# A change to a kernel

A Trainium2 kernel in raw Bass. Each change is traced through the code before it is run; then its result is given, and at the end why.

## The inputs

From the reference program:

~~~python
D_MODEL = 1024
BATCH = 1
SEQ = 256
DEPTH = 2
HEAD_DIM = 64
ROPE_THETA = 10000.0
LN_EPS = 1e-5
A_HEADS = 8
IDX_HEADS = 8
IDX_DIM = 32
DSA_TOPK = 256
DSA_QBLOCK = 128
B_HEADS = 8
B_GROUPS = ((128, 1), (512, 4), (2048, 16))
B_QBLOCK = 128
C_HEADS = 8
MOBA_BLOCK = 256
MOBA_TOPK = 3
MOBA_QCHUNK = 32
N_EXPERTS = 64
N_GROUPS = 8
TOPK_GROUPS = 4
TOP_K = 8
EXPERT_DIM = 256
SHARED_DIM = 256
ROUTED_SCALE = 2.5
ALPHA = (2 * DEPTH) ** 0.25
BETA = (8 * DEPTH) ** -0.25
IN_WIDTHS = (A_HEADS * HEAD_DIM, HEAD_DIM, HEAD_DIM, IDX_HEADS * IDX_DIM, IDX_DIM, IDX_HEADS,
             B_HEADS * HEAD_DIM, B_HEADS * HEAD_DIM, B_HEADS * HEAD_DIM,
             C_HEADS * HEAD_DIM, C_HEADS * HEAD_DIM, C_HEADS * HEAD_DIM,
             D_MODEL, D_MODEL, D_MODEL)
IN_WIDTH = sum(IN_WIDTHS)
kernel_name = 'hybrid_dsa_dilated_moba_moe_block'
F32 = jnp.float32
_drawn_inputs = setup_inputs
def setup_inputs(seed: int = 0) -> dict:
    key = jax.random.key(seed)
    ks = jax.random.split(key, 24)
    D, L = D_MODEL, DEPTH
    nrm = lambda k, shape, s: jax.random.normal(k, shape, F32) * s
    return {
        'x': nrm(ks[0], (BATCH, SEQ, D), 1.0),
        'c': nrm(ks[1], (BATCH, D), 1.0),
        'ada_w': nrm(ks[2], (L, D, 6 * D), 0.1 * D ** -0.5),
        'ada_b': nrm(ks[3], (L, 6 * D), 0.01),
        'w_in': nrm(ks[4], (L, D, IN_WIDTH), D ** -0.5),
        'ik_norm_g': 1.0 + nrm(ks[5], (L, IDX_DIM), 0.02),
        'ik_norm_b': nrm(ks[6], (L, IDX_DIM), 0.02),
        'w_br_a': nrm(ks[7], (L, A_HEADS * HEAD_DIM, D), (A_HEADS * HEAD_DIM) ** -0.5),
        'w_br_b': nrm(ks[8], (L, B_HEADS * HEAD_DIM, D), (B_HEADS * HEAD_DIM) ** -0.5),
        'w_br_c': nrm(ks[9], (L, C_HEADS * HEAD_DIM, D), (C_HEADS * HEAD_DIM) ** -0.5),
        'w_out': nrm(ks[10], (L, D, D), BETA * D ** -0.5),
        'ln1_g': 1.0 + nrm(ks[11], (L, D), 0.02),
        'ln1_b': nrm(ks[12], (L, D), 0.02),
        'w_router': nrm(ks[13], (L, D, N_EXPERTS), D ** -0.5),
        'router_bias': nrm(ks[14], (L, N_EXPERTS), 0.01),
        'w_gate': nrm(ks[15], (L, N_EXPERTS, D, EXPERT_DIM), D ** -0.5),
        'w_up': nrm(ks[16], (L, N_EXPERTS, D, EXPERT_DIM), D ** -0.5),
        'w_down': nrm(ks[17], (L, N_EXPERTS, EXPERT_DIM, D), BETA * EXPERT_DIM ** -0.5),
        'ws_gate': nrm(ks[18], (L, D, SHARED_DIM), D ** -0.5),
        'ws_up': nrm(ks[19], (L, D, SHARED_DIM), D ** -0.5),
        'ws_down': nrm(ks[20], (L, SHARED_DIM, D), BETA * SHARED_DIM ** -0.5),
        'ln2_g': 1.0 + nrm(ks[21], (L, D), 0.02),
        'ln2_b': nrm(ks[22], (L, D), 0.02),
    }
def setup_inputs(seed=0):
    import zlib
    import numpy as np
    out = dict(_drawn_inputs(seed))
    spreads = {}
    factors = {}
    for name, (base, spread) in spreads.items():
        noise = np.random.default_rng([zlib.crc32(name.encode()), seed]).standard_normal(out[name].shape)
        drawn = base * np.exp(spread * noise) if base else spread * noise
        out[name] = __import__('jax').numpy.asarray(drawn.astype(out[name].dtype))
    for name, factor in factors.items():
        out[name] = (out[name] * factor).astype(out[name].dtype)
    return out
~~~

## The kernel

This version passes the check below. Parts that the changes do not touch are left out, as marked.

~~~python
from contextlib import ExitStack
# ... lines 2 to 7 stand in the diff
P = 128
NEG = -1.0e30
SELECTED = -5.0e29
LIMIT = 64
def build(nc, x, cT, ada_w, adaT_b, ada_b, w_in, ik_gb, w_br_a, w_br_b, w_br_c, w_out, ln_gb,
          w_router, router_bias, w_gate, w_up, w_down, ws_gate, ws_up, ws_down,
          ident_c, perm_c, rope_c, ropei_tok_c, mask_c, before_c, slot_c, out):
    L, D, WIN = w_in.shape
    S = x.shape[0]
    E, F = w_gate.shape[1], w_gate.shape[3]
    DH, IH, ID = 64, 8, 32
    KD = D // P
    KF = F // P
    NT = S // P
    SC = 512
# ... lines 23 to 29 left out
    KALL = sum(KEYS)
    A_Q, A_SMALL, B_Q, B_K, B_V, C_Q, C_K, C_V, G_A = 0, 512, 936, 1448, 1960, 2472, 2984, 3496, 4008
# ... lines 32 to 46 stand in the diff
    NP = E // 2
    with ExitStack() as ctx:
        def sb(name, shape, dt=F32):
            return ctx.enter_context(nc.sbuf_tensor(name, shape, dt))
# ... lines 51 to 61 stand in the diff
        ropei_tok = sb("ropei_tok", [P, 2, NT, ID // 2])
        masks = sb("masks", [P, 3, KALL])
# ... lines 64 to 76 stand in the diff
        esum = sb("esum", [P, 4, NT])
        rden = sb("rden", [P, 4, NT])
# ... lines 79 to 90 stand in the diff
        def part(*shape):
# ... lines 92 to 107 left out
        oT = [part(4, S) for _ in range(3)]
# ... lines 109 to 114 left out
        lg = yacc[:].rearrange("p t d -> p (t d)")[:, 0:4 * KALL].rearrange("p (a n) -> p a n", a=4)
        pT = part(2, KALL)
# ... lines 117 to 132 stand in the diff
        ki_done = sb("ki_done", [P, 1])
# ... lines 134 to 143 left out
            (rbias[:].rearrange("p l e -> p (l e)"), router_bias.rearrange("l e -> (l e)").partition_broadcast(P)),
# ... lines 145 to 151 stand in the diff
        wd_free = sem("wd_free")
# ... lines 153 to 156 left out
        acc_ready = sem("acc_ready")
        mod_done = sem("mod_done")
        mod_read = sem("mod_read")
        xT_done = sem("xT_done")
        uT_ready = sem("uT_ready")
# ... lines 162 to 181 left out
        gb_done = sem("gb_done")
        eg_ready = sem("eg_ready")
        merged_done = sem("merged_done")
# ... lines 185 to 187 left out
        norm_done = sem("norm_done")
        router_done = sem("router_done")
# ... lines 190 to 193 left out
        sh_down = sem("sh_down")
# ... lines 195 to 197 left out
        def per_layer(name):
            return [sem(f"{name}{l}") for l in range(L)]
# ... lines 200 to 210 stand in the diff
        pool_chain = sem("pool_chain")
        out_stored = sem("out_stored")
        class Chain:
            def __init__(self, eng, s):
                self.eng, self.s, self.n, self.turn = eng, s, 0, 0
            def __call__(self, ins):
# ... lines 217 to 236 stand in the diff
                    sp.wait_ge(acc_ready, N_ADA * l + j + 1)
                elif kind in rope_at:
# ... lines 239 to 262 stand in the diff
                elif kind in WIN_AT or kind == "gate":
                    c0 = WIN_AT[kind] if kind in WIN_AT else G_A + j * SC
                    w = SMALL if kind == "small" else SC
# ... lines 266 to 274 stand in the diff
                elif kind == "ln":
# ... lines 276 to 287 stand in the diff
                for m, w in enumerate((w_gate, w_up)):
                    sp.dma_start(experts[:, slot, :, m, :],
                                 w[l, bass.ds(e0, 2)].rearrange("e (p k) c -> p e (k c)", k=KD)).then_inc(gu_landed[slot], 16)
                if used is not None:
                    sp.wait_ge(wd_free, used)
# ... lines 293 to 308 stand in the diff
            sp.wait_ge(norm_done, 2 * L)
            sp.dma_start(out.rearrange("(t p) d -> p t d", p=P), xs[:]).then_inc(out_stored, 16)
            sp.wait_ge(out_stored, 16)
        @block.gpsimd
        def _(pool):
# ... lines 314 to 327 left out
        def _(pe):
            mm = nc.tensor.matmul
# ... lines 330 to 336 left out
            def contract(dst, lhs, rhs, n):
# ... lines 338 to 357 stand in the diff
                    pe.wait_ge(rope_done, NROPE * l + r - 1)
# ... lines 359 to 365 stand in the diff
                    for b in range(blocks):
                        if r >= 2:
                            pe.wait_ge(raw_ready, NROPE * l + r - 1)
                        if name == "small" and b == 0:
                            for h in range(2):
                                ins = contract(pb[64 * h:64 * h + 64, r % 2, 0:S], lambda k: w[:, k, 0:DH],
                                               lambda k: uT[:, k, :], KD)
                        else:
# ... lines 374 to 381 stand in the diff
                        for t in range(NT):
# ... lines 383 to 385 left out
                            if g == 0:
                                contract(pb[:, 4 + t, 0:DH], lhs, lambda k: w[:, k, DH:2 * DH], KD)
                                ins = contract(pb[:, 4 + t, DH:DH + ID + IH], lhs, lambda k: w[:, k, 384:384 + ID + IH], KD)
# ... lines 389 to 397 stand in the diff
                pe.wait_ge(kiT_ready, l + 1)
                pe.wait_ge(rope_done, NROPE * (l + 1))
# ... lines 400 to 409 left out
            ORDER = [(br, h) for br in (1, 2, 0) for h in range(8)]
# ... lines 411 to 437 left out
            def attention(l):
                for i in range(HC + 3):
# ... lines 440 to 443 left out
                    if 3 <= i:
# ... lines 445 to 465 stand in the diff
                    for t in range(NT):
# ... lines 467 to 474 stand in the diff
                ins.then_inc(router_done, 1)
# ... lines 476 to 508 left out
            def compact(l):
                for k in range(KD):
                    for t in range(NT):
# ... lines 512 to 525 stand in the diff
                    pe.wait_ge(xg0_ready[l], n)
                    pe.wait_ge(gu_landed[slot], landed)
# ... lines 528 to 534 left out
                def turn(n, read):
# ... lines 536 to 554 stand in the diff
                    pe.wait_ge(hgT_ready[l], n)
                    pe.wait_ge(wd_landed[slot], landed)
                    for half in range(2):
                        pe.wait_ge((xg0_ready, xg1_ready)[half][l], bank_read)
# ... lines 559 to 584 left out
            for l in range(L):
                pe.wait_ge(consts_landed, 16 * N_CONSTS)
# ... lines 587 to 596 stand in the diff
                branches(l)
                mix_out(l)
                pe.wait_ge(norm_done, 2 * l + 1)
                transpose_x(2 * l + 1)
                router(l)
                wait_item(pe, l, ("sh_gu", 0))
                w = ring_ap(l, ("sh_gu", 0))
# ... lines 604 to 609 stand in the diff
                crowded = pe.value_load(flag[0:1, 0:1], min_val=0, max_val=1)
# ... lines 611 to 615 left out
        def _(act):
            def cp(dst, src):
                return nc.scalar.copy(dst, src)
# ... lines 619 to 622 left out
            def rotary(l, r):
                act.wait_ge(proj_done, NROPE * l + r + 1)
                if r >= 2:
                    act.wait_ge(rope_done, NROPE * l + r - 1)
                cp(raw[:, r % 2, :], pb[:, r % 2, 0:S]).then_inc(raw_ready, 1)
# ... lines 628 to 647 left out
            def heads_out(l, hp):
                act.wait_ge(pv_done, HC * l + 2 * hp + 2)
                br = (1, 2, 0)[hp // 4]
                cp(oT[br][:, hp % 4, :], pb[:, 4 + hp % 2, 0:S]).then_inc(o_read, 1)
            def all_tokens(l):
                with act.Fori(0, E // 4) as i:
                    for e in range(4):
# ... lines 655 to 657 left out
                        nc.scalar.activation(eh[:], pb[:, 0, :], ACT.Exp, scale=-1.0).then_inc(a_exp[l], 1)
                        if e % 2:
# ... lines 660 to 667 stand in the diff
                def step(i, q, last=False):
                    n = i * 2 + (q + 1)
                    act.wait_ge(gu_free, i * 2 + (NP * l + q + 1))
                    nc.scalar.activation(sig, pb[:, 2, 0:F], ACT.Exp, scale=-1.0).then_inc(sig_ready[l], 1)
                    if not last:
# ... lines 673 to 681 stand in the diff
# ... lines 682 to 685 left out
            for l in range(L):
# ... lines 687 to 695 left out
                for t in range(NT):
                    for h in range(IH):
# ... lines 698 to 700 left out
                        nc.scalar.activation(relu[:, i % 2, 0:KEYS[t]], pb[:, 4 + i % 2, 0:KEYS[t]], ACT.Relu,
                                             scale=float(ID) ** -0.5).then_inc(relu_ready, 1)
# ... lines 703 to 710 left out
                for j in range(NGB):
# ... lines 712 to 718 stand in the diff
                act.wait_ge(sh_gu_done, l + 1)
                nc.scalar.activation(eh[:], pb[:, 0, :], ACT.Exp, scale=-1.0).then_inc(sh_exp, 1)
# ... lines 721 to 727 left out
        def _(dve):
# ... lines 729 to 736 left out
            def mod_evacuate(l, j):
                dve.wait_ge(mod_done, N_ADA * l + j + 1)
# ... lines 739 to 776 stand in the diff
            def rotary(l, r):
                q = 2 if r in (5, 6) else 0
                dve.wait_ge(raw_ready, NROPE * l + r + 1)
                if r:
                    dve.wait_ge(rope_done, NROPE * l + r)
                v.tensor_tensor(ropetmp[:, 0, :], raw[:, r % 2, :], rope[:, q, :], ALU.mult)
                dve.wait_ge(perm_done, NROPE * l + r + 1)
                link(v.tensor_tensor(ropetmp[:, 1, :], pb[:, 2 + r % 2, 0:S], rope[:, q + 1, :], ALU.mult))
                v.tensor_tensor(ROPE_DST[r], ropetmp[:, 0, :], ropetmp[:, 1, :], ALU.add).then_inc(rope_done, 1)
# ... lines 786 to 859 left out
            def sigmoid_den(a, link=link):
                link(v.tensor_scalar(a, a, 1.0, None, ALU.add))
                link(v.reciprocal(a, a))
            def merge(l):
# ... lines 864 to 876 stand in the diff
                for t, half in PARTS:
# ... lines 878 to 957 left out
            def all_tokens(l):
# ... lines 959 to 977 left out
                for t, half in PARTS:
                    o = slice(half * 512, half * 512 + 512)
                    ins = v.tensor_tensor(yacc[:, t, o], yacc[:, t, o], g_bc[:, 1, o], ALU.mult)
# ... lines 981 to 989 stand in the diff
# ... lines 990 to 1005 left out
                def step(i, q, turn=0):
# ... lines 1007 to 1010 left out
                    v.tensor_tensor(h_tok, sig, pb[:, 2, F:2 * F], ALU.mult).then_inc(h_tok_ready[l], 1)
                    if turn < NP - 1:
# ... lines 1013 to 1022 stand in the diff
# ... lines 1023 to 1034 left out
                for t, half in PARTS:
                    o = slice(half * 512, half * 512 + 512)
# ... lines 1037 to 1049 stand in the diff
                        logits(l, i)
# ... lines 1051 to 1070 left out
    P, NEG = 128, np.float32(-1.0e30)
    NT = S // P
# ... lines 1073 to 1095 left out
        count = np.zeros(d.shape, np.int64)
# ... lines 1097 to 1103 left out
def kernel(**inputs):
# ... lines 1105 to 1109 left out
    L, D, KD = g["w_in"].shape[0], g["w_in"].shape[1], 8
# ... lines 1111 to 1126 left out
    for name, a in arrays.items():
        a = _np.ascontiguousarray(a)
        given[f"in_{name}"] = a
        args.append(nc.dram_tensor(f"in_{name}", a.shape, _mybir.dt.from_np(a.dtype), kind="ExternalInput").ap())
# ... lines 1131 to 1134 left out
~~~

## The check

Each version is built for the chip and then run in the instruction-level simulator with its race detector on. The run must end, and the outputs must be finite and agree with the reference within bounds. A version can fail by a data race, a semaphore race, a deadlock, NaN or inf, wrong values, a read of memory that it has not written, or a refusal by the build. The simulator fills memory that was never written with NaN and refuses most reads of bytes that still belong to an earlier tile.

## Change 1, to the kernel above

~~~diff
--- before.py
+++ after.py
@@ -2,6 +2,7 @@
 import concourse.bass as bass
 from concourse import mybir
 F32 = mybir.dt.float32
+F32R = mybir.dt.float32r
 ALU = mybir.AluOpType
 ACT = mybir.ActivationFunctionType
 AX = mybir.AxisListType
@@ -32,15 +33,31 @@
     SMALL = B_Q - A_SMALL
     assert WIN == G_A + 3 * D and D == 1024 and NT == 2 and F == 256
     N_ADA = 6 * D // SC
-    RING = 3
-    items = [("ada", j) for j in range(N_ADA)]
-    items += [("qa", 0), ("small", 0), ("qb", 0), ("kb", 0), ("vb", 0), ("qc", 0), ("kc", 0), ("vc", 0)]
-    for br in range(3):
-        items += [("gate", 2 * br), ("br", br), ("gate", 2 * br + 1)]
-    items += [("wout", 0), ("wout", 1), ("ln", 0), ("sh_gu", 0), ("sh_d", 0), ("ln", 1)]
-    NI = len(items)
-    WAVES = {it: n for n, it in enumerate(items)}
-    DMAS_OF = {"sh_gu": 2, "sh_d": 2, "ln": 2}
+    items = [(0, "ada", j) for j in range(4)]
+    for l in range(L):
+        for n, name in enumerate(("qa", "small", "qb", "kb", "vb", "qc", "kc", "vc")):
+            items += [(l, name, 0), (l, "ada", 4 + n)]
+        for n in range(6):
+            items += [(l, "gate", n), (l, "br", n)]
+            if l < L - 1 and n in (1, 2, 3, 4):
+                items.append((l + 1, "ada", n - 1))
+        items += [(l, "wout", 0), (l, "wout", 1), (l, "ln", 0), (l, "router", 0), (l, "sh_gu", 0), (l, "sh_d", 0),
+                  (l, "ln", 1), (l, "scratch", 0)]
+    UNITS, UNIT = 6, KD * F
+    ONE_UNIT = ("br", "ln", "router", "sh_d", "scratch")
+    N_DMAS = {"sh_gu": 2, "ln": 2, "scratch": 0}
+    start, landed, before_in = {}, {}, {}
+    owner, count, pos = [None] * UNITS, [0] * UNITS, 0
+    for it in items:
+        size = 1 if it[1] in ONE_UNIT else 2
+        pos = {("wout", 0): 0, ("ln", 1): 4}.get(it[1:], pos if pos + size <= UNITS else 0)
+        start[it] = pos
+        before_in[it] = {owner[u] for u in range(pos, pos + size)} - {None}
+        for u in range(pos, pos + size):
+            owner[u] = it
+        count[pos] += 16 * N_DMAS.get(it[1], 1)
+        landed[it] = count[pos]
+        pos = (pos + size) % UNITS
     WIN_AT = {"qa": A_Q, "small": A_SMALL, "qb": B_Q, "kb": B_K, "vb": B_V, "qc": C_Q, "kc": C_K, "vc": C_V}
     NROPE, NTOK, NIDX, NGB = 23, 6, NT * IH, 3 * KD
     CAP = 64
@@ -51,11 +68,23 @@
         def sem(name):
             return ctx.enter_context(nc.semaphore(name))
         pb = ctx.enter_context(nc.psum_tensor("pb", [P, 8, 512], F32))
-        ring = sb("ring", [P, RING, KD * SC])
+        ring = sb("ring", [P, UNITS * UNIT])
         experts = sb("experts", [P, 2, 2, 3, KD * F])
         xs = sb("xs", [P, NT, D])
-        uT = sb("uT", [P, KD, S])
-        yacc = sb("yacc", [P, NT, D])
+        with ExitStack() as shared:
+            def fp32(name, shape):
+                return shared.enter_context(nc.sbuf_tensor(name, shape, F32))
+            uT = fp32("uT", [P, KD, S])
+            acc = fp32("acc", [P, 2, SC])
+            yacc = fp32("yacc", [P, NT, D])
+            hbuf = fp32("hbuf", [P, 4 * S])
+            eh = fp32("eh", [P, KF * S])
+            sg = fp32("sg", [P, 2, S])
+        u_half = sb("u_half", [P, 2, NT, KD, P], F32R)
+        y_half = sb("y_half", [P, 2, D], F32R)
+        choose = sb("choose", [P, NT, P], F32R)
+        unchoose = sb("unchoose", [P, 2, S], F32R)
+        weigh = sb("weigh", [P, NT, P])
         ident = sb("ident", [P, P])
         perm = sb("perm", [P, 2, P])
         rope = sb("rope", [P, 4, S])
@@ -64,13 +93,11 @@
         CAUSAL, DILATED, INDEXED = 0, 1, 2
         ones = sb("ones", [P, P])
         g_bc = sb("g_bc", [P, 2, D])
-        modT = sb("modT", [P, 4, KD])
+        modT = sb("modT", [P, L, 4, KD])
         adaT_bias = sb("adaT_bias", [P, L, 4, KD])
         ikgb = sb("ikgb", [P, L, 2, ID])
         rbias = sb("rbias", [P, L, E])
         silu_c = sb("silu_c", [P, 3, KD])
-        acc = sb("acc", [P, 2, SC])
-        sg = sb("sg", [P, 2, S])
         small = sb("small", [P, 64])
         stats = sb("stats", [P, 4, 6])
         negmax = sb("negmax", [P, 4, NT])
@@ -79,12 +106,11 @@
         gates = sb("gates", [P, NT, E])
         rt = sb("rt", [P, 5, NT, E])
         top8 = sb("top8", [P, NT, 8, 8])
-        hbuf = sb("hbuf", [P, 4 * S])
+        gate_of = sb("gate_of", [P, 1])
         before = sb("before", [P, P])
         slots = sb("slots", [P, CAP])
         place = sb("place", [P, NT, E])
         flag = sb("flag", [P, 1], mybir.dt.int32)
-        eh = sb("eh", [P, KF * S])
         powc = sb("powc", [P, 2])
         lend = experts[:, 1].rearrange("p e m n -> p (e m n)")
         at = [0]
@@ -117,16 +143,6 @@
         raw = eh[:].rearrange("p (a n) -> p a n", a=2)
         ropetmp = hbuf[:, 512:1024].rearrange("p (a n) -> p a n", a=2)
         hT = hbuf[:, 0:KF * S].rearrange("p (k n) -> p k n", k=KF)
-        u_tok = uT[:].rearrange("p k n -> p (k n)").rearrange("p (t k c) -> p t k c", t=NT, k=KD)
-        yflat = yacc[:].rearrange("p t d -> p (t d)")
-        xg = yflat[:, 0:D].rearrange("p (k s) -> p k s", k=KD)
-        ysb = yflat[:, D:2 * D]
-        h_tok = hbuf[:, 0:F]
-        hgT = hbuf[:, F:2 * F].rearrange("p (k s) -> p k s", k=KF)
-        choose = hbuf[:, 2 * F:3 * F].rearrange("p (t s) -> p t s", t=NT)
-        weigh = hbuf[:, 3 * F:4 * F].rearrange("p (t s) -> p t s", t=NT)
-        weighT = eh[:].rearrange("p (a n) -> p a n", a=2)
-        sig = sg[:, 0, :]
         ki_rows = sb("ki_rows", [P, NT, ID + IH])
         ki_tmp = sb("ki_tmp", [P, NT, ID])
         ki_prod = sb("ki_prod", [P, 4, NT, ID // 2])
@@ -145,7 +161,7 @@
         ]
         N_CONSTS = len(CONST_LOADS)
         consts_landed = sem("consts_landed")
-        ring_landed = [sem(f"ring_landed{i}") for i in range(RING)]
+        ring_landed = [sem(f"ring_landed{u}") for u in range(UNITS)]
         gu_landed = [sem(f"gu_landed{i}") for i in range(2)]
         wd_landed = [sem(f"wd_landed{i}") for i in range(2)]
         gu_free = sem("gu_free")
@@ -200,11 +216,12 @@
         a_gu, a_exp, a_h, a_down, a_yacc, a_chain = (per_layer(n) for n in (
             "all_gu", "all_exp", "all_h", "all_down", "all_yacc", "all_chain"))
         utok_done, utok_ready = per_layer("utok_done"), per_layer("utok_ready")
+        utok_hi = per_layer("utok_hi")
         choose_ready, weigh_ready = per_layer("choose_ready"), per_layer("weigh_ready")
         xg_done, xg0_ready, xg1_ready = per_layer("xg_done"), per_layer("xg0_ready"), per_layer("xg1_ready")
         sig_ready, h_tok_ready = per_layer("sig_ready"), per_layer("h_tok_ready")
-        turned, hgT_ready, weighT_ready = per_layer("turned"), per_layer("hgT_ready"), per_layer("weighT_ready")
-        y0_done, y0_read, y1_read = per_layer("y0_done"), per_layer("y0_read"), per_layer("y1_read")
+        turned, hgT_ready, unchoose_ready = per_layer("turned"), per_layer("hgT_ready"), per_layer("unchoose_ready")
+        y0_done, y_hi, y_ready = per_layer("y0_done"), per_layer("y_hi"), per_layer("y_ready")
         scattered, c_chain = per_layer("scattered"), per_layer("compact_chain")
         yg_ready = sem("yg_ready")
         dve_chain = sem("dve_chain")
@@ -217,20 +234,23 @@
                 ins.then_inc(self.s, 1)
                 self.n += 1
                 self.eng.wait_ge(self.s, self.turn + self.n)
-        def ring_slot(l, item):
-            return (l * NI + WAVES[item]) % RING
         def ring_ap(l, item):
-            return ring[:, ring_slot(l, item)]
-        def dmas_upto(n_global):
-            return sum(DMAS_OF.get(items[n % NI][0], 1) for n in range(n_global % RING, n_global + 1, RING))
+            o = start[(l,) + item] * UNIT
+            return ring[:, o:o + UNIT * (1 if item[0] in ONE_UNIT else 2)]
         def wait_item(eng, l, item):
-            n = l * NI + WAVES[item]
-            eng.wait_ge(ring_landed[n % RING], 16 * dmas_upto(n))
+            eng.wait_ge(ring_landed[start[(l,) + item]], landed[(l,) + item])
+        def scratch(l):
+            a = ring_ap(l, ("scratch", 0))
+            return (a[:, 0:D].rearrange("p (k s) -> p k s", k=KD),
+                    a[:, D:D + F],
+                    a[:, D + F:D + 2 * F],
+                    a[:, D + 2 * F:D + 3 * F].rearrange("p (k s) -> p k s", k=KF),
+                    weigh)
         block = ctx.enter_context(nc.Block())
         @block.sync
         def _(sp):
-            def used(n):
-                l, (kind, j) = n // NI, items[n % NI]
+            def used(item):
+                l, kind, j = item
                 rope_at = {"qa": 4, "qb": 11, "kb": 15, "qc": 19, "kc": 23}
                 tok_at = {"small": 2, "vb": 4, "vc": 6}
                 if kind == "ada":
@@ -239,24 +259,27 @@
                     sp.wait_ge(proj_done, NROPE * l + rope_at[kind])
                 elif kind in tok_at:
                     sp.wait_ge(tok_done, NTOK * l + tok_at[kind])
-                elif kind == "gate":
+                elif kind in ("gate", "br"):
                     sp.wait_ge(gb_done, NGB * l + 4 * (j + 1))
-                elif kind == "br":
-                    sp.wait_ge(gb_done, NGB * l + KD * (j + 1))
                 elif kind == "wout":
                     sp.wait_ge(y_done, 4 * l + 2 * (j + 1))
                 elif kind == "ln":
                     sp.wait_ge(norm_done, 2 * l + j + 1)
                 elif kind == "sh_gu":
                     sp.wait_ge(sh_gu_done, l + 1)
+                elif kind == "router":
+                    sp.wait_ge(router_done, l + 1)
+                elif kind == "sh_d":
+                    sp.wait_ge(sh_down, l + 1)
                 else:
-                    sp.wait_ge(sh_down, l + 1)
-            def load_item(l, m):
-                n = l * NI + m
-                kind, j = items[m]
-                if n >= RING:
-                    used(n - RING)
-                dst, s = ring[:, n % RING], ring_landed[n % RING]
+                    sp.wait_ge(norm_done, 2 * l + 2)
+            def load_item(item):
+                l, kind, j = item
+                if kind == "scratch":
+                    return
+                for it in sorted(before_in[item], key=items.index):
+                    used(it)
+                dst, s = ring_ap(l, (kind, j)), ring_landed[start[item]]
                 if kind == "ada":
                     sp.dma_start(dst.rearrange("p (k c) -> p k c", k=KD),
                                  ada_w[l, :, j * SC:(j + 1) * SC].rearrange("(p k) c -> p k c", k=KD)).then_inc(s, 16)
@@ -266,9 +289,9 @@
                     sp.dma_start(dst.rearrange("p (k c) -> p k c", k=KD)[:, :, 0:w],
                                  w_in[l, :, c0:c0 + w].rearrange("(p k) c -> p k c", k=KD)).then_inc(s, 16)
                 elif kind == "br":
-                    w = (w_br_a, w_br_b, w_br_c)[j]
+                    w, c0 = (w_br_a, w_br_b, w_br_c)[j // 2], (j % 2) * SC
                     sp.dma_start(dst.rearrange("p (b c) -> p b c", b=4),
-                                 w[l].rearrange("(b p) c -> p b c", p=P)).then_inc(s, 16)
+                                 w[l, :, c0:c0 + SC].rearrange("(b p) c -> p b c", p=P)).then_inc(s, 16)
                 elif kind == "wout":
                     sp.dma_start(dst.rearrange("p (k c) -> p k c", k=KD),
                                  w_out[l, :, j * SC:(j + 1) * SC].rearrange("(k p) c -> p k c", p=P)).then_inc(s, 16)
@@ -276,12 +299,12 @@
                     for m in range(2):
                         sp.dma_start(dst[:, m * D:(m + 1) * D], ln_gb[l, j, m].partition_broadcast(P)).then_inc(s, 16)
                 elif kind == "sh_gu":
-                    sp.dma_start(dst[:, 0:KD * F], ws_gate[l].rearrange("(p k) c -> p (k c)", k=KD)).then_inc(s, 16)
-                    sp.dma_start(dst[:, KD * F:2 * KD * F], ws_up[l].rearrange("(p k) c -> p (k c)", k=KD)).then_inc(s, 16)
+                    for m, w in enumerate((ws_gate, ws_up)):
+                        sp.dma_start(dst[:, m * UNIT:(m + 1) * UNIT], w[l].rearrange("(p k) c -> p (k c)", k=KD)).then_inc(s, 16)
+                elif kind == "sh_d":
+                    sp.dma_start(dst, ws_down[l].rearrange("(p k) c -> p (k c)", k=KF)).then_inc(s, 16)
                 else:
-                    sp.dma_start(dst[:, 0:KF * D], ws_down[l].rearrange("(p k) c -> p (k c)", k=KF)).then_inc(s, 16)
-                    sp.dma_start(dst[:, KF * D:KF * D + KD * E],
-                                 w_router[l].rearrange("(p k) c -> p (k c)", k=KD)).then_inc(s, 16)
+                    sp.dma_start(dst[:, 0:KD * E], w_router[l].rearrange("(p k) c -> p (k c)", k=KD)).then_inc(s, 16)
             def load_pair(l, slot, e0, used=None):
                 if used is not None:
                     sp.wait_ge(gu_free, used)
@@ -293,16 +316,21 @@
                 sp.dma_start(experts[:, slot, :, 2, :],
                              w_down[l, bass.ds(e0, 2)].rearrange("e (p k) c -> p e (k c)", k=KF)).then_inc(wd_landed[slot], 16)
             EARLY = 2
+            at = 0
             for l in range(L):
-                for m in range(EARLY if l else 0, NI):
-                    load_item(l, m)
-                    if items[m] == ("vc", 0):
+                end = items.index((l, "scratch", 0))
+                while at < end:
+                    load_item(items[at])
+                    if items[at] == (l, "ada", 10):
                         load_pair(l, 0, 0, NP * l if l else None)
+                    at += 1
+                at += 1
                 sp.wait_ge(y_done, 4 * (l + 1))
                 load_pair(l, 1, 2)
                 if l < L - 1:
-                    for m in range(EARLY):
-                        load_item(l + 1, m)
+                    for _ in range(EARLY):
+                        load_item(items[at])
+                        at += 1
                 with sp.Fori(1, NP // 2) as i:
                     for slot in range(2):
                         load_pair(l, slot, i * 4 + 2 * slot, i * 2 + (NP * l + slot - 1))
@@ -338,20 +366,20 @@
                 for k in range(n):
                     ins = mm(dst, lhs(k), rhs(k), start=(k == 0), stop=(k == n - 1))
                 return ins
-            def modulation(l):
-                for j in range(N_ADA):
-                    pe.wait_ge(acc_ready, N_ADA * l + j + 1)
-                    if j >= 2:
-                        pe.wait_ge(mod_read, N_ADA * l + j - 1)
-                    if j // 2 in (2, 5):
-                        ins = mm(pb[:, 5 + j % 2, :], ones[:], acc[:, j % 2, :], start=True, stop=True)
-                    else:
-                        q = (0, 1, None, 2, 3)[j // 2]
-                        h = 64 * (j % 2)
-                        for k in range(KD):
-                            ins = mm(pb[h:h + 64, 7, q * KD + k:q * KD + k + 1], acc[:, j % 2, k::KD], ones[:, 0:1],
-                                     start=True, stop=True)
-                    ins.then_inc(mod_done, 1)
+            def modulation(l, j):
+                a = N_ADA * l + j
+                pe.wait_ge(acc_ready, a + 1)
+                if a >= 2:
+                    pe.wait_ge(mod_read, a if j in (5, 11) else a - 1)
+                if j // 2 in (2, 5):
+                    ins = mm(pb[:, 6, :], ones[:], acc[:, j % 2, :], start=True, stop=True)
+                else:
+                    q = (0, 1, None, 2, 3)[j // 2]
+                    h = 64 * (j % 2)
+                    for k in range(KD):
+                        ins = mm(pb[h:h + 64, 7, q * KD + k:q * KD + k + 1], acc[:, j % 2, k::KD], ones[:, 0:1],
+                                 start=True, stop=True)
+                ins.then_inc(mod_done, 1)
             def rotate_half(r, l):
                 pe.wait_ge(raw_ready, NROPE * l + r + 1)
                 if r >= 2:
@@ -359,7 +387,7 @@
                 mm(pb[:, 2 + r % 2, 0:S], perm[:, 1 if r in (5, 6) else 0, :], raw[:, r % 2, :], start=True, stop=True)\
                     .then_inc(perm_done, 1)
             def projections(l):
-                r = 0
+                r = turned_upto = 0
                 for name, blocks in (("qa", 4), ("small", 3), ("qb", 4), ("kb", 4), ("vb", 0), ("qc", 4), ("kc", 4), ("vc", 0)):
                     wait_item(pe, l, (name, 0))
                     w = ring_ap(l, (name, 0)).rearrange("p (k c) -> p k c", k=KD)
@@ -374,8 +402,9 @@
                             c0 = b * P if name != "small" else 2 * DH + (b - 1) * P
                             ins = contract(pb[:, r % 2, 0:S], lambda k: w[:, k, c0:c0 + P], lambda k: uT[:, k, :], KD)
                         ins.then_inc(proj_done, 1)
-                        if r:
+                        if turned_upto < r:
                             rotate_half(r - 1, l)
+                            turned_upto = r
                         r += 1
                     if name in ("small", "vb", "vc"):
                         g = ("small", "vb", "vc").index(name)
@@ -389,9 +418,14 @@
                             else:
                                 ins = contract(pb[:, 4 + t, :], lhs, lambda k: w[:, k, :], KD)
                             ins.then_inc(tok_done, 1)
-                rotate_half(r - 1, l)
+                            if turned_upto < r:
+                                rotate_half(r - 1, l)
+                                turned_upto = r
+                    for j in {"small": (4,), "qb": (5,), "kb": (6,), "vb": (7,), "qc": (8,), "kc": (9,), "vc": (10, 11)}.get(name, ()):
+                        modulation(l, j)
             def indexer(l):
                 pe.wait_ge(ki_ready, l + 1)
+                pe.wait_ge(mod_read, N_ADA * (l + 1))
                 for t in range(NT):
                     ins = nc.tensor.transpose(pb[:, 6, t * P:(t + 1) * P], ki_tok[:, t * P:(t + 1) * P], ident[:])
                 ins.then_inc(kiT_done, 1)
@@ -445,21 +479,23 @@
                         values(l, i - 3)
             def branches(l):
                 pe.wait_ge(o_read, HC // 2 * (l + 1))
-                for br in range(3):
-                    wait_item(pe, l, ("br", br))
-                    wb = ring_ap(l, ("br", br)).rearrange("p (b c) -> p b c", b=4)
-                    for k in range(KD):
-                        j = br * KD + k
-                        if k % 4 == 0:
-                            wait_item(pe, l, ("gate", 2 * br + k // 4))
-                        wg = ring_ap(l, ("gate", 2 * br + k // 4)).rearrange("p (k c) -> p k c", k=KD)
-                        if j >= 2:
-                            pe.wait_ge(merged_done, NGB * l + j - 1)
-                        contract(pb[:, 2 + j % 2, 0:S], lambda b: wb[:, b, k * P:(k + 1) * P], lambda b: oT[br][:, b, :], 4)
-                        contract(pb[:, j % 2, 0:S], lambda q: wg[:, q, (k % 4) * P:(k % 4 + 1) * P],
-                                 lambda q: uT[:, q, :], KD).then_inc(gb_done, 1)
+                for j in range(NGB):
+                    br, k, n = j // KD, j % KD, j // 4
+                    if j % 4 == 0:
+                        wait_item(pe, l, ("gate", n))
+                        wait_item(pe, l, ("br", n))
+                        wg = ring_ap(l, ("gate", n)).rearrange("p (k c) -> p k c", k=KD)
+                        wb = ring_ap(l, ("br", n)).rearrange("p (b c) -> p b c", b=4)
+                    if j >= 2:
+                        pe.wait_ge(merged_done, NGB * l + j - 1)
+                    c = slice((k % 4) * P, (k % 4 + 1) * P)
+                    contract(pb[:, 2 + j % 2, 0:S], lambda b: wb[:, b, c], lambda b: oT[br][:, b, :], 4)
+                    contract(pb[:, j % 2, 0:S], lambda q: wg[:, q, c], lambda q: uT[:, q, :], KD).then_inc(gb_done, 1)
+                    if l < L - 1 and j in (9, 14, 19, 23):
+                        modulation(l + 1, (9, 14, 19, 23).index(j))
             def mix_out(l):
                 pe.wait_ge(merged_done, NGB * (l + 1))
+                pe.wait_ge(mod_read, min(N_ADA * (l + 1) + 4, N_ADA * L))
                 for half in range(2):
                     wait_item(pe, l, ("wout", half))
                     w = ring_ap(l, ("wout", half)).rearrange("p (k c) -> p k c", k=KD)
@@ -467,8 +503,8 @@
                         contract(pb[:, 4 + 2 * half + t, :], lambda k: mergedT[:, k, t * P:(t + 1) * P],
                                  lambda k: w[:, k, :], KD).then_inc(y_done, 1)
             def router(l):
-                wait_item(pe, l, ("sh_d", 0))
-                w = ring_ap(l, ("sh_d", 0))[:, KF * D:KF * D + KD * E].rearrange("p (k c) -> p k c", k=KD)
+                wait_item(pe, l, ("router", 0))
+                w = ring_ap(l, ("router", 0))[:, 0:KD * E].rearrange("p (k c) -> p k c", k=KD)
                 pe.wait_ge(uT_ready, 2 * KD * (l + 1))
                 for t in range(NT):
                     ins = contract(pb[:, 2, t * E:(t + 1) * E], lambda k: uT[:, k, t * P:(t + 1) * P], lambda k: w[:, k, :], KD)
@@ -512,14 +548,15 @@
                         o = (k % 4) * P
                         ins = nc.tensor.transpose(pb[:, 2 * t + k // 4, o:o + P], uT[:, k, t * P:(t + 1) * P], ident[:])
                 ins.then_inc(utok_done[l], 1)
-                pe.wait_ge(utok_ready[l], 2)
+                pe.wait_ge(utok_ready[l], NT)
+                xg, _, h_tok, hgT, weigh = scratch(l)
                 def gather(n, read):
                     pe.wait_ge(choose_ready[l], n)
                     for k in range(KD):
                         if read is not None and k % 4 == 0:
-                            pe.wait_ge((y0_read, y1_read)[k // 4][l], read)
-                        ins = contract(pb[:, k // 4, (k % 4) * P:(k % 4 + 1) * P], lambda t: u_tok[:, t, k, :],
-                                       lambda t: choose[:, t, :], NT)
+                            pe.wait_ge(y_ready[l], read * 2 - 1 + k // 4)
+                        ins = contract(pb[:, k // 4, (k % 4) * P:(k % 4 + 1) * P], lambda n: u_half[:, n % 2, n // 2, k, :],
+                                       lambda n: choose[:, n // 2, :], 2 * NT)
                         if k % 4 == 3:
                             ins.then_inc(xg_done[l], 1)
                 def up(n, slot, landed):
@@ -536,19 +573,21 @@
                     pe.wait_ge(h_tok_ready[l], n)
                     pe.wait_ge(weigh_ready[l], n)
                     if read is not None:
-                        pe.wait_ge(weighT_ready[l], read)
+                        pe.wait_ge(unchoose_ready[l], read)
                     for k in range(KF):
                         nc.tensor.transpose(pb[:, 3, k * P:(k + 1) * P], h_tok[:, k::KF], ident[:])
                     for t in range(NT):
                         ins = nc.tensor.transpose(pb[:, 3, S + t * P:S + (t + 1) * P], weigh[:, t, :], ident[:])
                     ins.then_inc(turned[l], 1)
                 def scatter(n, parity, last=False):
-                    pe.wait_ge(weighT_ready[l], n)
+                    pe.wait_ge(unchoose_ready[l], n)
                     for half in range(2):
-                        pe.wait_ge((y0_read, y1_read)[half][l], n)
+                        pe.wait_ge(y_ready[l], n * 2 - 1 + half)
                         for t in range(NT):
-                            ins = mm(pb[:, 4 + 2 * half + t, :], weighT[:, parity, t * P:(t + 1) * P],
-                                     ysb[:, half * 512:(half + 1) * 512], start=False, stop=True, skip_group_check=True)
+                            for part in range(2):
+                                ins = mm(pb[:, 4 + 2 * half + t, :], unchoose[:, parity, t * P:(t + 1) * P],
+                                         y_half[:, part, half * 512:(half + 1) * 512], start=False, stop=True,
+                                         skip_group_check=True)
                     if last:
                         ins.then_inc(scattered[l], 1)
                 def down_pair(n, slot, landed, bank_read):
@@ -587,10 +626,11 @@
                 pe.wait_ge(ones_ready, 1)
                 if l:
                     pe.wait_ge(norm_done, 2 * l)
-                modulation(l)
+                if l == 0:
+                    for j in range(4):
+                        modulation(0, j)
                 transpose_x(2 * l)
                 pe.wait_ge(uT_ready, KD * (2 * l + 1))
-                pe.wait_ge(mod_read, N_ADA * (l + 1))
                 projections(l)
                 indexer(l)
                 attention(l)
@@ -604,6 +644,7 @@
                 gate_up(w[:, 0:KD * F].rearrange("p (k c) -> p k c", k=KD),
                         w[:, KD * F:2 * KD * F].rearrange("p (k c) -> p k c", k=KD), sh_gu_done)
                 pe.wait_ge(sh_h, l + 1)
+                wait_item(pe, l, ("sh_d", 0))
                 down(ring_ap(l, ("sh_d", 0))[:, 0:KF * D].rearrange("p (k c) -> p k c", k=KF), sh_down)
                 places(l)
                 pe.wait_ge(flag_ready, l + 1)
@@ -660,8 +701,11 @@
                             act.wait_ge(a_down[l], i * 4 + (e + 1))
                             act.sem_inc(wd_free, 1)
             def compact(l):
+                xg, sig, _, hgT, _ = scratch(l)
                 act.wait_ge(utok_done[l], 1)
-                cp(u_tok[:, 0].rearrange("p k c -> p (k c)"), pb[:, 0:2, :].rearrange("p b n -> p (b n)")).then_inc(utok_ready[l], 1)
+                for t in range(NT):
+                    cp(u_half[:, 0, t].rearrange("p k c -> p (k c)"), pb[:, 2 * t:2 * t + 2, :].rearrange("p b n -> p (b n)"))\
+                        .then_inc(utok_hi[l], 1)
                 def gathered(n):
                     act.wait_ge(xg_done[l], n * 2 - 1)
                     cp(xg[:, 0:4, :].rearrange("p k s -> p (k s)"), pb[:, 0, :]).then_inc(xg0_ready[l], 1)
@@ -673,9 +717,12 @@
                         gathered(n + 1)
                     act.wait_ge(turned[l], n)
                     cp(hgT.rearrange("p k s -> p (k s)"), pb[:, 3, 0:F]).then_inc(hgT_ready[l], 1)
-                    cp(weighT[:, q % 2, :], pb[:, 3, F:2 * F]).then_inc(weighT_ready[l], 1)
-                    act.wait_ge(y0_done[l], n)
-                    cp(ysb[:, 0:512], pb[:, 0, :]).then_inc(y0_read[l], 1)
+                    for half in range(2):
+                        act.wait_ge(*((wd_free, i * 2 + (NP * l + q + 1)) if half else (y0_done[l], n)))
+                        if not half:
+                            act.wait_ge(unchoose_ready[l], n)
+                        nc.scalar.mul(y_half[:, 0, half * 512:(half + 1) * 512], pb[:, half, :], gate_of[:, 0:1])\
+                            .then_inc(y_hi[l], 1)
                 gathered(1)
                 step(0, 0)
                 with act.Fori(0, (NP - 4) // 2) as i:
@@ -712,7 +759,7 @@
                     act.wait_ge(gb_done, NGB * l + j + 1)
                     if j >= 2:
                         act.wait_ge(merged_done, NGB * l + j - 1)
-                    nc.scalar.activation(sg[:, j % 2, :], pb[:, j % 2, 0:S], ACT.Exp, scale=-1.0).then_inc(eg_ready, 1)
+                    nc.scalar.activation(sg[:, j % 2, :], pb[:, j % 2, 0:S], ACT.Sigmoid).then_inc(eg_ready, 1)
                 act.wait_ge(router_done, l + 1)
                 nc.scalar.activation(rt[:, 0, :, :], pb[:, 2, 0:NT * E].rearrange("p (t e) -> p t e", t=NT), ACT.Exp,
                                      scale=-1.0).then_inc(er_ready, 1)
@@ -739,38 +786,33 @@
                 piece, half = j // 2, j % 2
                 if piece in (2, 5):
                     q = (piece - 2) // 3
-                    if piece == 2 and half == 0:
+                    if j == 4:
                         dve.wait_ge(gbias_landed, 32 * (l + 1))
                     a = g_bc[:, q, half * SC:(half + 1) * SC]
-                    v.scalar_tensor_tensor(a, pb[:, 5 + half, :], 1.0, a, ALU.add, ALU.add).then_inc(mod_read, 1)
+                    v.scalar_tensor_tensor(a, pb[:, 6, :], 1.0, a, ALU.add, ALU.add).then_inc(mod_read, 1)
                 else:
                     q = (0, 1, None, 2, 3)[piece]
                     h = slice(64 * half, 64 * half + 64)
-                    v.scalar_tensor_tensor(modT[h, q, :], pb[h, 7, q * KD:(q + 1) * KD], float(q % 2),
+                    v.scalar_tensor_tensor(modT[h, l, q, :], pb[h, 7, q * KD:(q + 1) * KD], float(q % 2),
                                            adaT_bias[h, l, q, :], ALU.add, ALU.add).then_inc(mod_read, 1)
-            def modulation(l):
-                for j in range(N_ADA):
-                    wait_item(dve, l, ("ada", j))
-                    w = ring_ap(l, ("ada", j)).rearrange("p (k c) -> p k c", k=KD)
-                    if j >= 2:
-                        dve.wait_ge(mod_done, N_ADA * l + j - 1)
-                    a = acc[:, j % 2, :]
-                    link(v.tensor_scalar(a, w[:, 0, :], silu_c[:, 1, 0:1], None, ALU.mult))
-                    for k in range(1, KD):
-                        ins = v.scalar_tensor_tensor(a, w[:, k, :], silu_c[:, 1, k:k + 1], a, ALU.mult, ALU.add)
-                        if k < KD - 1:
-                            link(ins)
-                    ins.then_inc(acc_ready, 1)
-                    if j:
-                        mod_evacuate(l, j - 1)
-                mod_evacuate(l, N_ADA - 1)
-                dve.wait_ge(mod_read, N_ADA * (l + 1))
+            def modulation(l, j):
+                wait_item(dve, l, ("ada", j))
+                w = ring_ap(l, ("ada", j)).rearrange("p (k c) -> p k c", k=KD)
+                if N_ADA * l + j >= 2:
+                    dve.wait_ge(mod_done, N_ADA * l + j - 1)
+                a = acc[:, j % 2, :]
+                link(v.tensor_scalar(a, w[:, 0, :], silu_c[:, 1, 0:1], None, ALU.mult))
+                for k in range(1, KD):
+                    ins = v.scalar_tensor_tensor(a, w[:, k, :], silu_c[:, 1, k:k + 1], a, ALU.mult, ALU.add)
+                    if k < KD - 1:
+                        link(ins)
+                ins.then_inc(acc_ready, 1)
             def modulate(n):
                 for k in range(KD):
                     dve.wait_ge(xT_done, KD // 2 * n + k // 2 + 1)
                     q = 2 * (n % 2)
-                    v.tensor_scalar(uT[:, k, :], pb[:, k // 2, (k % 2) * S:(k % 2 + 1) * S], modT[:, q + 1, k:k + 1],
-                                    modT[:, q, k:k + 1], ALU.mult, ALU.add).then_inc(uT_ready, 1)
+                    v.tensor_scalar(uT[:, k, :], pb[:, k // 2, (k % 2) * S:(k % 2 + 1) * S], modT[:, n // 2, q + 1, k:k + 1],
+                                    modT[:, n // 2, q, k:k + 1], ALU.mult, ALU.add).then_inc(uT_ready, 1)
             ROPE_DST = [qT[0][:, b, :] for b in range(4)] + [kT[0][:, 0, :]] + [qiT[:, b, :] for b in range(2)]
             for br in (1, 2):
                 ROPE_DST += [qT[br][:, b, :] for b in range(4)] + [kT[br][:, b, :] for b in range(4)]
@@ -864,13 +906,19 @@
                 for j in range(NGB):
                     dve.wait_ge(eg_ready, NGB * l + j + 1)
                     a = sg[:, j % 2, :]
-                    sigmoid_den(a)
                     m = mergedT[:, j % KD, :]
                     if j < KD:
                         v.tensor_tensor(m, a, pb[:, 2 + j % 2, 0:S], ALU.mult).then_inc(merged_done, 1)
                     else:
                         link(v.tensor_tensor(a, a, pb[:, 2 + j % 2, 0:S], ALU.mult))
                         v.tensor_tensor(m, m, a, ALU.add).then_inc(merged_done, 1)
+                    if l < L - 1 and j in (7, 12, 17, 22):
+                        n = (7, 12, 17, 22).index(j)
+                        modulation(l + 1, n)
+                        if n:
+                            mod_evacuate(l + 1, n - 1)
+                if l < L - 1:
+                    mod_evacuate(l + 1, 3)
                 dve.wait_ge(merged_done, NGB * (l + 1))
             PARTS = [(t, half) for half in range(2) for t in range(NT)]
             def norm(n, weighted=False):
@@ -981,9 +1029,12 @@
                 ins.then_inc(yg_ready, 1)
             def compact(l):
                 link = Chain(dve, c_chain[l])
-                dve.wait_ge(utok_done[l], 1)
-                v.tensor_copy(u_tok[:, 1].rearrange("p k c -> p (k c)"), pb[:, 2:4, :].rearrange("p b n -> p (b n)"))\
-                    .then_inc(utok_ready[l], 1)
+                xg, sig, h_tok, _, weigh = scratch(l)
+                for t in range(NT):
+                    dve.wait_ge(utok_hi[l], t + 1)
+                    v.tensor_tensor(u_half[:, 1, t].rearrange("p k c -> p (k c)"),
+                                    pb[:, 2 * t:2 * t + 2, :].rearrange("p b n -> p (b n)"),
+                                    u_half[:, 0, t].bitcast(F32).rearrange("p k c -> p (k c)"), ALU.subtract).then_inc(utok_ready[l], 1)
                 def choice(e0, gathered):
                     if gathered is not None:
                         dve.wait_ge(xg_done[l], gathered)
@@ -1013,10 +1064,16 @@
                         gathered(n + 1)
                     if turn < NP - 2:
                         choice(e0 + 4, None)
+                    dve.wait_ge(hgT_ready[l], n)
+                    v.tensor_reduce(gate_of[:], pb[:, 3, F:2 * F], AX.X, ALU.add)
+                    v.tensor_scalar(unchoose[:, q % 2, :], pb[:, 3, F:2 * F], 0.0, None, ALU.is_gt).then_inc(unchoose_ready[l], 1)
                     if turn < NP - 1:
                         weights(e0 + 2, n)
-                    dve.wait_ge(wd_free, i * 2 + (NP * l + q + 1))
-                    v.tensor_copy(ysb[:, 512:1024], pb[:, 1, :]).then_inc(y1_read[l], 1)
+                    for half in range(2):
+                        dve.wait_ge(y_hi[l], i * 4 + (2 * q + half + 1))
+                        o = slice(half * 512, (half + 1) * 512)
+                        v.scalar_tensor_tensor(y_half[:, 1, o], pb[:, half, :], gate_of[:, 0:1], y_half[:, 0, o].bitcast(F32),
+                                               ALU.mult, ALU.subtract).then_inc(y_ready[l], 1)
                 choice(0, None)
                 weights(0, None)
                 gathered(1)
@@ -1037,13 +1094,25 @@
                     ins = v.tensor_tensor(yacc[:, t, o], pb[:, 4 + 2 * half + t, :], g_bc[:, 1, o], ALU.mult)
                 ins.then_inc(yg_ready, 1)
             for l in range(L):
-                modulation(l)
+                if l == 0:
+                    for j in range(4):
+                        modulation(0, j)
+                        if j:
+                            mod_evacuate(0, j - 1)
+                    mod_evacuate(0, 3)
+                    dve.wait_ge(mod_read, 4)
                 modulate(2 * l)
-                for r in range(7):
-                    rotary(l, r)
-                indexer_keys(l)
-                for r in range(7, NROPE):
-                    rotary(l, r)
+                r = 0
+                for n, (blocks, evacuated) in enumerate(((4, ()), (3, (4,)), (4, (5,)), (4, (6,)), (0, (7,)), (4, (8,)), (4, (9,)),
+                                                         (0, (10, 11)))):
+                    for _ in range(blocks):
+                        rotary(l, r)
+                        r += 1
+                    modulation(l, 4 + n)
+                    if n == 1:
+                        indexer_keys(l)
+                    for j in evacuated:
+                        mod_evacuate(l, j)
                 indexer(l)
                 for i in range(HC + 1):
                     if i < HC:
~~~

### Trace

1. Inventory, in diff order.
- `F32R` is added. `RING` and `WAVES` give way to `items`, `start`, `landed`, `before_in` over 6 units of 2048 words.
- `uT, acc, yacc, hbuf, eh, sg` come from an inner `ExitStack` that closes. `u_half, y_half, choose, unchoose, weigh` follow. `modT` gains a layer index and `gate_of` is new.
- There are six `ring_landed` semaphores, plus `utok_hi`, `unchoose_ready`, `y_hi`, `y_ready`. `scratch(l)` carves a ring unit.
- SP: `used`, `load_item` and the load loop change.
- PE: modulation is spread over projections and branches (banks 6, 7). `rotate_half` moves, gather and scatter use F32R halves.
- ACT: `Sigmoid` into `sg`, `y_half[:, 0]`. DVE: residual halves, `gate_of`, `unchoose`, spread modulation.

2. Does the inner stack overlay live memory? In words the old group is uT 2048, acc 1024, yacc 2048, hbuf 1024, eh 512, sg 512 = 7168. The new group is 4096 + 2048 + 256 + 512 + 256 = 7168. With stack allocation, `ident` starts after both, so only the two groups share bytes: `u_half` covers uT, acc and yacc[:, 0]; `y_half` covers yacc[:, 1] and hbuf; `choose` and `unchoose` cover eh and half of sg; `weigh` the rest of sg. Ring size is unchanged (3*4096 = 6*2048 words), and `modT` grows 128 bytes.

3. Who still reads the covered bytes when `compact` writes? uT's last readers are PE's transposes, ended by `utok_done`, which ACT awaits before `u_half[:, 0]`. acc's last reader is VectorE's `norm(2 * l)`, which uses it as `tmp_y` and ends in `norm_done`, which PE awaits before those transposes. The removed aliases already used yacc, hbuf, eh and sg as compact scratch. The final `yacc` write follows the scatter, whose end is `scattered`; its wait line is among those left out. Acc is the only newly borrowed buffer, and it is idle there.

4. Ring positions, layer 0: ada0 at 0, ada1 2, ada2 4, ada3 0, qa 2, ada4 4, small 0, ada5 2, qb 4, up to vc 0, ada11 2, gate0 4, br0 0, gate1 1, br1 3, ada'0 4, gate2 0, br2 2, ada'1 3, gate3 0 (5+2 > 6), br3 2, ada'2 3, gate4 0, br4 2, ada'3 3, gate5 0, br5 2, wout 0 and 2, ln0 4, router 5, sh_gu 0, sh_d 2, ln1 4, scratch 5. Layer 1 starts with qa at 0 and ada4 at 2. Every load waits for all previous owners, so two DMAs never share a landing semaphore in flight. That matters because the Trainium skill's DMA page says a partial count can be filled by a second transfer.

5. Can the branch loads deadlock? ada'1 (units 3, 4) waits for br1 and ada'0; DVE uses ada'0 after j = 7, which needs only gates 0 and 1. gate3 needs gate2 used (`gb_done` 12). DVE takes ada'1 after j = 12, needing gate3, which is loaded before ada'2 waits on ada'1. ada'2 goes at j = 17 with gate4, loaded before ada'3; ada'3 at j = 22 with gate5. PE's modulation at j = 9, 14, 19, 23 each follows the DVE sum by at least one merged block. DVE's evacuations of 0, 1, 2 at 12, 17, 22 follow PE's 9, 14, 19. No cycle.

6. Projections. DVE does modulation(4) after rotary 3; rotary 3 needs `rotate_half(3)`, which PE issues in small's first block. small's unit needs only ada3. modulation(5) follows rotary 6, whose rotation PE now issues inside small's token loop, before qb. kb's units need ada5, then free. Rotary 14 is rotated in vb's loop, 22 in vc's. For the last, modulation(11) needs `mod_done` for j = 9, issued after kc. PE j = 11 waits `mod_read` 11, which evacuation 10 gives. It drains.

7. PSUM during spread modulation. Bank 6 serves j = 4, 5, 10, 11; for 5 and 11 the wait is `a`, so the previous read is over, and j = 10 finds 0..8 evacuated. In bank 7, halves use partitions 0..63 and 64..127, distinct quadrants, with the same half guarded by `a - 1`. Projections use banks 0 to 5. `indexer` waits for all twelve before bank 6, and `mix_out` waits `min(N_ADA*(l+1)+4, N_ADA*L)` before banks 4 to 7.

8. Modulation values. `modT[:, l]` keeps the next layer's early j 0, 1, 2, 3 apart from the current q 2, 3. Layer 0 waits `mod_read` 4. For layer 1, evacuation 3 precedes many DVE waits. `acc_ready` and `mod_done` counts run 0..3, 4..11, 12..15, 16..23, matching N_ADA*l + j.

9. Merge. `Sigmoid` replaces exp, add and reciprocal, so removing `sigmoid_den` leaves the same value. ACT's `merged_done` j-1 wait still guards `sg`.

10. Token halves. ACT writes hi for t into F32R, `utok_hi` t+1, DVE subtracts hi from the same banks. PE waits `utok_ready` 2 before gathering into banks 0 and 1. ACT may read banks 2, 3 while VectorE subtracts for t 0 in banks 0, 1: no shared bank. Four terms (t 0 hi, t 0 lo, t 1 hi, t 1 lo) cover NT*2. Operands are both F32R, with compute engines as writers.

11. `gate_of` and `unchoose`. DVE waits `hgT_ready` n, so ACT has left bank 3. The row sum gives the one gate of each slot, and `is_gt` gives 0 or 1. Does ACT see `gate_of`? It waits `unchoose_ready` n, posted by the following DVE instruction; the VectorE stream finishes in order, as rotary's unlinked first product also requires. DVE reads `gate_of` only after `y_hi`, so its own read-after-write has a semaphore, one of the cures that the skill's VectorE page names. The next overwrite waits `hgT_ready` n+1, posted by ACT after its products of n.

12. `y_half`. ACT's half 0 waits `y0_done` n, half 1 `wd_free`; DVE waits `y_hi` = 4i + 2q + half + 1 = 2n - 1 + half. First trip: 1, 2; n = 2: 3, 4; n = NP = 32: 63, 64. PE scatter and gather wait `y_ready` with the same form, and each DVE post comes after ACT's read of that bank. The overwrite guards are the old ones. ACT now depends on DVE's `unchoose_ready`, but DVE's step only precedes it with `gathered(n + 1)`, which ACT itself performs first. No new cycle appears; PE's exact order is left out.

13. `scratch`: xg 1024 + three of 256 = 1792 of 2048 words. Router's weights there were read before `utok_done`; layer 1's small waits `norm_done` 2l+2. Sizes: sh_d 2048, ln 2048, router 512, br 2048 all fit one unit.

14. No fault is found. The riskiest new access is the F32R overlay, chiefly `u_half` over uT and acc; `act.wait_ge(utok_done[l], 1)` and, for acc, PE's earlier wait on `norm_done` close it. What remains open is builder handling of the overlay and of F32R operands. The forecast is a pass.

Verdict before the run: it passes the check (chance of passing: 77 in 100).

### Result

The version passed the check.

## Why change 1 passed

A near version deadlocked:

~~~text
DeadlockException: Deadlock detected!
simulate(): machine quiescent with 9 timeline(s) still parked — deadlock:
  Core 0: PE waits for DVE, DVE waits for PE.
  The program has branches, so an instruction said to be still to come may never run.
  Core 0: PE is stuck at I-643 (EventSemaphore, just before kernel.py:381): acc_ready (Sem117) is 7 and must be >= 8. DVE I-5636 (TensorScalarPtr, kernel.py:804) would add 1, but comes 10 instructions after I-5617, where DVE is stuck; 16 more instructions would add to it.
[cut]
~~~

From that version to this one (the hunks that bear on the fault; 4 others are left out):

~~~diff
--- before.py
+++ after.py
@@ -389,5 +388,5 @@
                     .then_inc(perm_done, 1)
             def projections(l):
-                r = 0
+                r = turned_upto = 0
                 for name, blocks in (("qa", 4), ("small", 3), ("qb", 4), ("kb", 4), ("vb", 0), ("qc", 4), ("kc", 4), ("vc", 0)):
                     wait_item(pe, l, (name, 0))
@@ -404,6 +403,7 @@
                             ins = contract(pb[:, r % 2, 0:S], lambda k: w[:, k, c0:c0 + P], lambda k: uT[:, k, :], KD)
                         ins.then_inc(proj_done, 1)
-                        if r:
+                        if turned_upto < r:
                             rotate_half(r - 1, l)
+                            turned_upto = r
                         r += 1
                     if name in ("small", "vb", "vc"):
@@ -419,7 +419,9 @@
                                 ins = contract(pb[:, 4 + t, :], lhs, lambda k: w[:, k, :], KD)
                             ins.then_inc(tok_done, 1)
+                            if turned_upto < r:
+                                rotate_half(r - 1, l)
+                                turned_upto = r
                     for j in {"small": (4,), "qb": (5,), "kb": (6,), "vb": (7,), "qc": (8,), "kc": (9,), "vc": (10, 11)}.get(name, ()):
                         modulation(l, j)
-                rotate_half(r - 1, l)
             def indexer(l):
                 pe.wait_ge(ki_ready, l + 1)
~~~

The place most easily broken is where PE and VectorE interleave `modulation` with the rotations. VectorE finishes kb's rotaries, r = 11 to 14, before `modulation(l, 7)`. `rotary(l, 14)` waits `perm_done` at 15 in layer 0, which only `rotate_half(14, l)` posts. PE runs `modulation(l, 7)` after vb and waits `acc_ready` at 8.

The near version called `rotate_half(r - 1, l)` only inside the block loop (`if r:`) and once after all projections. vb has 0 blocks, so rotation 14 would have come in qc's first block, behind PE's own wait. The message fits: `acc_ready` "is 7 and must be >= 8" on PE, that is sums 0 to 6 posted, and "PE waits for DVE, DVE waits for PE". VectorE's semaphore at I-5617 is not named; it is likely `perm_done`, since the missing increment comes 10 instructions later.

The passing version adds to the token loop of small, vb and vc `if turned_upto < r:` with `rotate_half(r - 1, l)`. Rotation 14 is therefore issued in vb, before `modulation(l, 7)`. `turned_upto` also stops qb's and qc's first blocks from repeating a rotation. The deciding rule is the code's: an in-order instruction stream must issue what the other engine needs before waiting on it.

The trace in hindsight. The forecast was right. Step 6 decided it: "Rotary 14 is rotated in vb's loop" is the needed fact, though the step never states that PE's `modulation(l, 7)` follows vb and waits for the sum behind that rotary. Step 4 is false in "two DMAs never share a landing semaphore in flight": `ln` and `sh_gu` each start two on one semaphore, and their `landed` counts both, 32. Step 12 is false in "only precedes it with `gathered(n + 1)`": `choice(e0 + 4, None)` and a wait on `hgT_ready` also precede it. Steps 3 and 12 rested on left-out lines for `scattered` and PE's order. Step 14's doubt about the overlay and F32R operands is settled for the build and simulator; a chip was not run.

To carry over. When work that waits on another engine is moved between loop iterations, check iterations with zero trips: anything normally issued one iteration late that the other engine needs before the awaited increment, such as a rotation here, must still be issued before the new wait.
